# A change to a kernel

A Trainium2 kernel in Tile. Each change is traced through the code before it is run; then its result is given, and at the end why.

## The inputs

From the reference program:

~~~python
D_MODEL = 1024
BATCH = 1
SEQ = 2048
DEPTH = 1
DEC_BATCH = 1
DEC_SEQ = 2048
PAST_LEN = 128
HEAD_DIM = 64
N_HEADS = 8
N_KV_HEADS = 2
Q_PER_KV = N_HEADS // N_KV_HEADS
ATTN_WIDTH = N_HEADS * HEAD_DIM
KV_WIDTH = N_KV_HEADS * HEAD_DIM
N_FGROUPS = 8
FGROUP_DIM = 64
F_WIDTH = N_FGROUPS * FGROUP_DIM
MIX_WIDTH = ATTN_WIDTH + F_WIDTH
IN_WIDTH = ATTN_WIDTH + 2 * KV_WIDTH + ATTN_WIDTH + F_WIDTH + F_WIDTH
PLE_DIM = 256
GRID_W = 64
Q_BLOCK = 128
ROPE_THETA = 10000.0
EPS = 1e-6
kernel_name = "hybrid_gqa_fnet_encoder"
_drawn_inputs = setup_inputs
def setup_inputs(seed: int = 0) -> dict:
    key = jax.random.key(seed)
    ks = jax.random.split(key, 16)
    f32 = jnp.float32
    nrm = lambda k, shape, s: jax.random.normal(k, shape, f32) * s
    return {
        "x_prompt": nrm(ks[0], (BATCH, SEQ, D_MODEL), 1.0),
        "x_sample": nrm(ks[1], (DEC_BATCH, DEC_SEQ, D_MODEL), 1.0),
        "p_prompt": nrm(ks[2], (DEPTH, BATCH, SEQ, PLE_DIM), 1.0),
        "p_sample": nrm(ks[3], (DEPTH, DEC_BATCH, DEC_SEQ, PLE_DIM), 1.0),
        "g_norm": 1.0 + nrm(ks[4], (DEPTH, D_MODEL), 0.02),
        "w_in": nrm(ks[5], (DEPTH, D_MODEL, IN_WIDTH), D_MODEL ** -0.5),
        "g_q": 1.0 + nrm(ks[6], (DEPTH, HEAD_DIM), 0.02),
        "g_k": 1.0 + nrm(ks[7], (DEPTH, HEAD_DIM), 0.02),
        "w_fmix": nrm(ks[8], (DEPTH, N_FGROUPS, FGROUP_DIM, FGROUP_DIM), FGROUP_DIM ** -0.5),
        "w_out": nrm(ks[9], (DEPTH, MIX_WIDTH, D_MODEL), MIX_WIDTH ** -0.5),
        "g_ple": 1.0 + nrm(ks[10], (DEPTH, D_MODEL), 0.02),
        "w_ple_gate": nrm(ks[11], (DEPTH, D_MODEL, D_MODEL), D_MODEL ** -0.5),
        "w_ple": nrm(ks[12], (DEPTH, PLE_DIM, D_MODEL), PLE_DIM ** -0.5),
        "g_final": 1.0 + nrm(ks[13], (D_MODEL,), 0.02),
    }
def setup_inputs(seed=0):
    import zlib
    import numpy as np
    out = dict(_drawn_inputs(seed))
    spreads = {}
    factors = {'g_norm': 7.738,
     'g_q': 8.0,
     'g_k': 8.0,
     'g_ple': 64.0,
     'g_final': 7.503,
     'p_prompt': 2.987,
     'p_sample': 2.979,
     'w_ple_gate': 4.461,
     'w_ple': 2.982}
    for name, (base, spread) in spreads.items():
        noise = np.random.default_rng([zlib.crc32(name.encode()), seed]).standard_normal(out[name].shape)
        drawn = base * np.exp(spread * noise) if base else spread * noise
        out[name] = __import__('jax').numpy.asarray(drawn.astype(out[name].dtype))
    for name, factor in factors.items():
        out[name] = (out[name] * factor).astype(out[name].dtype)
    return out
~~~

## The kernel

This version passes the check below. Parts that the changes do not touch are left out, as marked.

~~~python
import math
from contextlib import ExitStack
import numpy as np
import concourse.bass as bass
import concourse.tile as tile
import concourse.bass_isa as bass_isa
from concourse import mybir
F32 = mybir.dt.float32
F16 = mybir.dt.float16
I32 = mybir.dt.int32
AF = mybir.ActivationFunctionType
ALU = mybir.AluOpType
AX = mybir.AxisListType
PSUM = bass.MemoryType.PSUM
SEQ = 2048
DM = 1024
NT = 16
# ... lines 18 to 20 left out
W_EXP = 14
# ... lines 22 to 36 left out
WHOLE = 2 * NT - 2
# ... lines 38 to 47 left out
def base_order():
    p = np.arange(64)
    order = np.zeros((NT, 128), int)
# ... lines 51 to 60 left out
def token_order():
    return base_order().reshape(2, NT // 2, 128).transpose(1, 0, 2).reshape(NT, 128)
def shape_constants():
    f = np.float32
    inv = (f(10000.0) ** (-np.arange(16, dtype=f) / f(16))).astype(f)
    row = np.repeat(np.arange(32, dtype=f), 64)
# ... lines 67 to 73 left out
    for t in range(1, 8):
        groups.append([t + 16 * i for i in range(4)] + [16 - t + 16 * i for i in range(4)])
# ... lines 76 to 89 left out
    def spectrum(g, tok):
# ... lines 91 to 93 left out
        mm = 128 - m if conj else m
        i, slot = (0, 1) if mm == 64 else (groups[g].index(mm), 0)
        sg = -1.0 if conj else 1.0
        for t in range(1, 8):
            a = 2 * np.pi * ((t * tok) % SEQ) / SEQ
            ev[2 * i + slot, t], od[2 * i + slot, t] = np.cos(a), np.sin(a)
            if mm not in (0, 64):
                ev[2 * i + 1, t], od[2 * i + 1, t] = sg * np.sin(a), -sg * np.cos(a)
        alt = (-1.0) ** ((tok + sg * -mm) // 128)
        if mm != 64:
            ev[i, 0], ev[8 + i, 0] = 1.0, alt
            if mm:
# ... lines 106 to 144 left out
class Build:
    def __init__(self, ctx, tc, a, y):
# ... lines 147 to 151 left out
        self.st = ep(tc.tile_pool(name="st", bufs=2))
        self.psF = ep(tc.tile_pool(name="psF", bufs=1, space=PSUM))
        self.psG = ep(tc.tile_pool(name="psG", bufs=2, space=PSUM))
        self.grouped, self.last_stores = False, nc.sync
# ... lines 156 to 162 left out
        self.qTd = [d(f"qTd{s}", (NT, 128, 8, 128), F16) for s in range(2)]
        self.kTd = [d(f"kTd{s}", (2, 128, NT // 2, 3, 128), F16) for s in range(2)]
        self.vd = [d(f"vd{s}", (2, 128, NT, 64), F32) for s in range(2)]
        self.gd = [d(f"gd{s}", (128, NT // 2, 512), F32) for s in range(2)]
        self.gxd = [d(f"gxd{s}", (64, EVEN), F32) for s in range(2)]
        self.gfd = [d(f"gfd{s}", (NT, 128, 512), F32) for s in range(2)]
        self.fod = [d(f"fod{s}", (NT, 128, 512), F32) for s in range(2)]
# ... lines 170 to 172 left out
    def bank(self):
        self.nx += 1
        if self.grouped:
            p, n = (self.psF, "ps_f") if self.psX is None else (self.psG, "ps_g")
        elif self.psX is not None and self.nx % 8 < 5:
            p, n = self.psX, "ps_x"
        else:
            p, n = (self.psF, "ps_f") if self.nx % (8 if self.psX is not None else 3) % 5 == 2 else (self.psG, "ps_g")
        return p.tile([128, 512], F32, name=n)
    def group_bank(self):
        p, n = (self.psX, "ps_x") if self.psX is not None else (self.psG, "ps_g")
        return p.tile([128, 512], F32, name=n)
    def defer(self, fn, first=False):
        if self.dq is None:
# ... lines 187 to 192 left out
        (self.d1 if first else self.dq).append(go)
        return tk
    def defer_slow(self, fn):
        if self.dq is None:
# ... lines 197 to 202 left out
        self.slow.append(go)
# ... lines 204 to 217 left out
    def after(self, ticket, more=0):
        while self.dq is not None and (ticket[0] is None or self.nflush <= ticket[0] + more):
# ... lines 220 to 222 left out
    def rsqrt(self, x, n, u="", e=None, st=None):
        st = st or self.st
        e = e or self.nc.vector
        tl = lambda m: st.tile([128, n], F32, name=f"rs{u}{n}_{m}", tag=f"rs{u}{n}_{m}", bufs=2)
        y, hx = tl("y"), tl("hx")
        e.tensor_scalar(out=y[:].bitcast(I32), in0=x.bitcast(I32), scalar1=-0.5, scalar2=float(0x5F3759DF),
                        op0=ALU.mult, op1=ALU.add)
        e.tensor_scalar(out=hx[:], in0=x, scalar1=-0.5, scalar2=None, op0=ALU.mult)
        for it in range(3):
            t, z = tl("t"), tl(f"z{it}")
# ... lines 233 to 235 left out
            w = z if it < 2 else tl("w")
            if e is self.nc.vector:
                e.scalar_tensor_tensor(out=w[:], in0=t[:], scalar=c, in1=y[:], op0=ALU.add, op1=ALU.mult)
            else:
                e.tensor_scalar(out=t[:], in0=t[:], scalar1=c, scalar2=None, op0=ALU.add)
                e.tensor_tensor(out=w[:], in0=t[:], in1=y[:], op=ALU.mult)
            if it == 2:
                e.tensor_tensor(out=z[:], in0=y[:], in1=w[:], op=ALU.add)
            y = z
        return y
    def pow2(self, name, m, exp):
        nc, st = self.nc, self.st
        mm = st.tile([128, 1], F32, name="p2_mm")
        nc.gpsimd.partition_all_reduce(mm[:], m, 128, bass_isa.ReduceOp.max)
        return self.pow2_all(name, mm, exp)
    def pow2_all(self, name, mm, exp):
        nc, st = self.nc, self.st
        p = st.tile([128, 1], F32, name="p2_p")
        nc.vector.tensor_scalar(out=p[:], in0=mm[:], scalar1=1e-30, scalar2=None, op0=ALU.max)
        nc.vector.tensor_scalar(out=p[:].bitcast(I32), in0=p[:].bitcast(I32), scalar1=0x7F800000,
                                scalar2=None, op0=ALU.bitwise_and)
        s = self.keep(name + "_s", [128, 1])
        i = self.keep(name + "_i", [128, 1])
        nc.vector.tensor_scalar(out=s[:].bitcast(I32), in0=p[:].bitcast(I32), scalar1=-1,
                                scalar2=(254 + exp) << 23, op0=ALU.mult, op1=ALU.add)
        nc.vector.tensor_scalar(out=i[:], in0=p[:], scalar1=2.0 ** -exp, scalar2=None, op0=ALU.mult)
        return s, i
    def scaled(self, name, ap, f):
        t = self.keep(name, [128, 1])
        self.nc.vector.tensor_scalar(out=t[:], in0=ap, scalar1=f, scalar2=None, op0=ALU.mult)
# ... lines 266 to 272 stand in the diff
        e = w[:, :EVEN].rearrange("p (h c) -> p h c", c=33)[:, :, 1:32]
        o = w[:, EVEN:].rearrange("p (h c) -> p h c", c=31)
        g.tensor_tensor(out=e, in0=e, in1=o, op=ALU.add)
        g.scalar_tensor_tensor(out=o, in0=o, scalar=-2.0, in1=e, op0=ALU.mult, op1=ALU.add)
    def weights(self, blocks, stage, ahead):
        nc, st = self.nc, self.st
        sl = {}
        def load(i):
            if i < 8 * len(blocks):
                _, src, cols, _, _ = blocks[i // 8]
                sl[i] = stage(i % 8, cols)
                nc.sync.dma_start(sl[i], src[i % 8 * 128:(i % 8 + 1) * 128, :])
        for i in range(ahead):
            load(i)
            yield "loaded" if i == 7 else 0.0
        for b, (name, src, cols, g, dest) in enumerate(blocks):
            mx = st.tile([128, 8], F32, name="w_mx")
            for k in range(8):
                if name == "f":
                    self.fold_cols(sl[8 * b + k])
                nc.vector.tensor_reduce(out=mx[:, k:k + 1], in_=sl[8 * b + k], op=ALU.max, axis=AX.X,
                                        apply_absolute_value=True)
                yield 0.0
            if g is not None:
                m2 = st.tile([128, 8], F32, name="w_m2")
                nc.vector.tensor_tensor(out=m2[:], in0=mx[:], in1=g[:], op=ALU.mult)
                mx = m2
            m1 = st.tile([128, 1], F32, name="w_m1")
            nc.vector.tensor_reduce(out=m1[:], in_=mx[:], op=ALU.max, axis=AX.X, apply_absolute_value=True)
            mm = st.tile([128, 1], F32, name="p2_mm")
            nc.gpsimd.partition_all_reduce(mm[:], m1[:], 128, bass_isa.ReduceOp.max)
            if name == "ga":
                nc.gpsimd.tensor_tensor(out=m1[:], in0=m1[:], in1=mm[:], op=ALU.add)
            yield 0.0
            s, i = self.pow2_all("w_" + name, mm, W_EXP)
            self.sc[name] = i
            if g is not None:
                gs = st.tile([128, 8], F32, name="w_gs")
# ... lines 311 to 313 left out
            for k in range(8):
                w = sl.pop(8 * b + k)
                f = gs[:, k:k + 1] if g is not None else s[:]
                nc.scalar.activation(dest[:, 0, k, :], w, AF.Copy, scale=f)
                nc.vector.scalar_tensor_tensor(out=dest[:, 1, k, :], in0=w, scalar=f, in1=dest[:, 0, k, :],
                                               op0=ALU.mult, op1=ALU.subtract)
                del w
                load(8 * b + k + ahead)
                yield "split" if k == 7 else 0.0
    def weights_far(self, specs, pool):
        nc, st = self.nc, self.st
# ... lines 325 to 337 left out
        for j, (w, k) in enumerate(slices):
            load(j + AH)
            nc.vector.tensor_reduce(out=mx[:, w, k:k + 1], in_=sl.pop(j)[:], op=ALU.max, axis=AX.X,
                                    apply_absolute_value=True)
            yield
        for w, (_, _, g) in enumerate(specs):
            if g is not None:
                nc.vector.tensor_tensor(out=mx[:, w], in0=mx[:, w], in1=g[:], op=ALU.mult)
        m, mm, p = [st.tile([128, n], F32, name=f"wf_{x}", bufs=1) for x in ("m", "mm", "p")]
        nc.vector.tensor_reduce(out=m[:], in_=mx[:], op=ALU.max, axis=AX.X, apply_absolute_value=True)
        nc.gpsimd.partition_all_reduce(mm[:], m[:], 128, bass_isa.ReduceOp.max)
# ... lines 349 to 351 left out
        nc.vector.tensor_scalar(out=p[:], in0=mm[:], scalar1=1e-30, scalar2=None, op0=ALU.max)
        nc.vector.tensor_scalar(out=p[:].bitcast(I32), in0=p[:].bitcast(I32), scalar1=0x7F800000,
                                scalar2=None, op0=ALU.bitwise_and)
        nc.vector.tensor_scalar(out=s[:].bitcast(I32), in0=p[:].bitcast(I32), scalar1=-1,
                                scalar2=(254 + W_EXP) << 23, op0=ALU.mult, op1=ALU.add)
        nc.vector.tensor_scalar(out=i[:], in0=p[:], scalar1=2.0 ** -W_EXP, scalar2=None, op0=ALU.mult)
        f = {}
        for w, (name, src, g) in enumerate(specs):
# ... lines 360 to 364 left out
            if g is not None:
# ... lines 366 to 369 left out
        yield
        for j, (w, k) in enumerate(slices):
            load(j + len(slices) + AH)
            x = sl.pop(j + len(slices))
            o = pool.tile([128, 2, 512], F16, name="w_o", tag="w2k", bufs=self.nw2k)
            nc.scalar.activation(o[:, 0, :], x[:], AF.Copy, scale=f[w, k])
            nc.vector.scalar_tensor_tensor(out=o[:, 1, :], in0=x[:], scalar=f[w, k], in1=o[:, 0, :],
                                           op0=ALU.mult, op1=ALU.subtract)
            nc.sync.dma_start(self.wd[specs[w][0]][:, :, k, :], o[:])
            yield
    def embed_rows(self, pool):
        nc, st = self.nc, self.st
        src = [self.a[n].rearrange("a o (t r) d -> r (a o t) d", t=NT) for n in ("p_prompt", "p_sample")]
        self.ptd = nc.dram_tensor("ptd", (2 * NT, 128, 4, 128), F16, kind="Internal").ap()
        self.pb = self.keep("pb", [128, 2 * NT])
        tl = {}
        def load(i):
            if i < NT:
# ... lines 388 to 415 stand in the diff
            nc.sync.dma_start(self.ptd[2 * i:2 * i + 2].rearrange("t p k r -> p t k r"), pT[:])
            del x, hl, pT
    def transpose_hl(self, hl, out):
        self.nc.sync.dma_start_transpose(out.rearrange("p b k r -> p (b k) r"), hl[:].rearrange("p b c -> p (b c)"))
    def mm(self, ps, lhs, rhs, n=512, ks=8):
        i = 0
        for k in range(ks):
            for ia, ib in SPLIT3:
                self.nc.tensor.matmul(ps, lhs(ia, k), rhs(ib, k), start=(i == 0), stop=(i == 3 * ks - 1))
                i += 1
            if k + 1 < ks:
                yield 3 * n / 2400
        yield 3 * n / 2400
    def load_dft1x(self, pool, dma):
        self.dft1x = pool.tile([128, 5, 64], F32, name="dft1x", bufs=1)
        dma(self.dft1x[:], self.a["c_dft1"][1:6, :, :64].rearrange("v p c -> p v c"))
    def setup(self, tmp):
        nc, a = self.nc, self.a
# ... lines 434 to 448 left out
    def setup2(self, tmp):
        nc, a, st = self.nc, self.a, self.st
        self.gqk = []
        for n in ("g_q", "g_k"):
            gb = self.gb[n]
            m = st.tile([128, 1], F32, name="g_m")
            nc.vector.tensor_reduce(out=m[:], in_=gb[:], op=ALU.max, axis=AX.X, apply_absolute_value=True)
# ... lines 456 to 464 left out
            self.gqk.append(t)
    def channel_map(self, pool):
        nc, a = self.nc, self.a
        tl = lambda n, *s: pool.tile(list(s), F32, name=n, tag="w2k", bufs=self.nw2k)
        m12, wf = tl("m12", 64, 4, 128), tl("wfm", 64, 8, 64)
        bd = [tl("bd", 128, 512) for _ in range(2)]
# ... lines 471 to 485 left out
    def scales(self):
        st = self.st
# ... lines 488 to 509 left out
    def scales3(self):
        for n in ("pg0", "pg1"):
            self.sc["h_" + n] = self.scaled("h_" + n, self.sc[n][:], 0.5 / U_SC)
        for n in ("wp0", "wp1"):
            h = self.scaled("h_" + n, self.sc[n][:], 0.5 * 2.0 ** -W_EXP)
            self.sc["p_" + n] = self.keep("p_" + n, [128, 2 * NT])
            self.nc.vector.tensor_scalar(out=self.sc["p_" + n][:], in0=self.pb[:], scalar1=h[:], scalar2=None,
                                         op0=ALU.mult)
    def xrow(self, s, t):
        v = self.a["x_prompt" if s == 0 else "x_sample"]
        return v.rearrange("o (t r) d -> t (o r) d", t=NT)[t]
    def project(self, P, PU, W, early, later, wkv, wq, wf, wgf, wga, bg, mid):
        nc, st = self.nc, self.st
        CH, NC = 2, NT // 2
# ... lines 524 to 527 left out
        X, SU, R, HL, U, Z, QN, T1, QS, VL, RT, PQ, PK, KD, KS = ({} for _ in range(15))
        stores, stores_next = [], []
        ok = lambda j: j is not None and 0 <= j < n
# ... lines 531 to 539 left out
        def load_x(i, tt):
# ... lines 541 to 543 left out
                X.setdefault(i, []).append(x)
        def sq_u(i):
            SU[i] = st.tile([128, CH], F32, name="n_su", bufs=3)
            for tt in range(CH):
                j = P.tile([128, 2 * DM], F16, name="jk", tag="sq", bufs=1)
                nc.scalar.activation(j[:, :DM], X[i][tt][:], AF.Square, accum_out=SU[i][:, tt:tt + 1])
# ... lines 550 to 553 left out
        def newton(iq, iu, sq):
            ms = P.tile([128, 11 * CH], F32, name="n_ms", bufs=2)
            q, u = ms[:, :10 * CH].rearrange("p (t h) -> p t h", t=CH), ms[:, 10 * CH:]
            if sq is not None:
                ss = P.tile([128, CH, 10], F32, name="q_ss", bufs=2)
                nc.vector.tensor_reduce(out=ss[:], in_=sq[:], op=ALU.add, axis=AX.X)
                for m, sl, _, _ in heads:
                    nc.vector.tensor_scalar(out=q[:, :, sl], in0=ss[:, :, sl], scalar1=self.sc["ms_" + m][:],
                                            scalar2=EPS, op0=ALU.mult, op1=ALU.add)
            else:
                nc.vector.memset(ms[:, :10 * CH], 1.0)
            if iu is not None:
                nc.vector.tensor_scalar(out=u, in0=SU.pop(iu)[:], scalar1=1.0 / DM / U_SC ** 2,
                                        scalar2=EPS / U_SC ** 2, op0=ALU.mult, op1=ALU.add)
            else:
                nc.vector.memset(u, 1.0)
            r = self.rsqrt(ms[:], 11 * CH, "q", st=P)
            if iu is not None:
                R[iu] = r[:, 10 * CH:]
            if sq is not None:
# ... lines 574 to 579 left out
        def hi_u(i):
            HL[i] = []
            for tt in range(CH):
                hl = PU.tile([128, 2, DM], F16, name="hl", bufs=2)
                nc.scalar.activation(hl[:, 0, :], X[i][tt][:], AF.Copy, scale=R[i][:, tt:tt + 1])
                HL[i].append(hl)
        def lo_u(i, tt):
# ... lines 587 to 591 left out
            nc.vector.scalar_tensor_tensor(out=hl[:, 1, :], in0=X[i][tt][:], scalar=R[i][:, tt:tt + 1],
                                           in1=hl[:, 0, :], op0=ALU.mult, op1=ALU.subtract)
            self.transpose_hl(hl, uc[:, tt])
            if tt == 1:
                del X[i], HL[i], R[i]
        def mm_q(i, tt):
            PQ[i, tt] = self.bank()
            uc = U[i]
            self.drain(self.mm(PQ[i, tt][:], lambda b, k: uc[:, tt, b, k, :], lambda b, k: W["q"][:, b, k, :]))
        def mm_kv(i, tt):
            PK[i, tt] = self.bank()
            uc = U[i]
            self.drain(self.mm(PK[i, tt][:, :256], lambda b, k: uc[:, tt, b, k, :], lambda b, k: W["kv"][:, b, k, :],
                               256))
        def mm_tile(i, tt):
            s, c = steps[i]
            t = c * CH + tt
            if tt == 0:
                Z[i] = (P.tile([128, CH, 10, 64], F32, name="z", bufs=2),
                        P.tile([128, CH, 2, 64], F32, name="vs", bufs=2))
            z, vs = Z[i]
            if (i, tt) not in PQ:
                mm_q(i, tt)
                mm_kv(i, tt)
            pq, pkv = PQ.pop((i, tt)), PK.pop((i, tt))
            nc.scalar.activation(z[:, tt, 0:8, :], v3(pq[:]), AF.Copy)
            nc.scalar.activation(z[:, tt, 8:10, :], v3(pkv[:, 0:128]), AF.Copy)
            nc.scalar.activation(vs[:, tt], v3(pkv[:, 128:256]), AF.Copy, scale=V_SC)
# ... lines 620 to 627 stand in the diff
            QN[i] = qn = P.tile([128, CH, 10, 64], F32, name="qn", bufs=1)
            nc.gpsimd.tensor_tensor(out=qn[:], in0=Z[i][0][:], in1=rs[:].unsqueeze(3).to_broadcast([128, CH, 10, 64]),
                                    op=ALU.mult)
            T1[i] = t1 = P.tile([128, CH, 10, 64], F32, name="t1", bufs=2)
            rt = RT[i]
            for _, sl, nh, g in heads:
                nc.gpsimd.tensor_tensor(out=t1[:, :, sl, :], in0=qn[:, :, sl, :],
                                        in1=rt[:, g, :, 0:64].unsqueeze(2).to_broadcast([128, CH, nh, 64]),
                                        op=ALU.mult)
            del Z[i]
        def rope_q(i):
            qn, t1, rt = QN.pop(i), T1[i], RT.pop(i)
            t2 = P.tile([128, CH, 10, 64], F32, name="t2", bufs=1)
            r5 = lambda ap: ap.rearrange("p h (a b c) -> p h a b c", a=2, b=2)
            for _, sl, nh, g in heads:
                for tt in range(CH):
                    gv = rt[:, g, tt, 64:128].rearrange("p (a b c) -> p a b c", a=2, b=2)
                    for b in range(2):
# ... lines 646 to 649 left out
            nc.gpsimd.tensor_tensor(out=t1[:], in0=t1[:], in1=t2[:], op=ALU.add)
# ... lines 651 to 664 left out
        def lo_q(i):
# ... lines 666 to 676 left out
            for tt in range(CH):
# ... lines 678 to 680 left out
                stores_next.append(lambda t=t, qT=qT: self.last_stores.dma_start(self.qTd[s][t], qT[:]))
# ... lines 682 to 684 left out
            stores_next.append(lambda: self.last_stores.dma_start(self.kTd[s][:, :, c].rearrange("v p y r -> p v y r"), kT[:]))
        def sweep_part(us):
            while us > 0 and sweeps:
                try:
                    us -= next(sweeps[0])
                    if done:
                        done.append(True)
# ... lines 692 to 695 left out
                except StopIteration:
                    del sweeps[0]
        sweeps, done = [], []
        UF, FT, FS = {}, {}, {}
        def fold_u(i, h):
            FT[h] = P.tile([128, CH, 512], F32, name="f_t", tag="t2", bufs=1)
            x = lambda b: U[i][:, :, b, 4 * h:4 * h + 4, :].rearrange("p t k r -> p t (k r)")
            nc.gpsimd.tensor_tensor(out=FT[h][:], in0=x(0), in1=x(1), op=ALU.add)
        def fold_s(i, h):
            x = FT.pop(h)
            FS[h] = P.tile([128, 2, 512], F32, name="f_s", tag="sq", bufs=1)
            for y, op in enumerate((ALU.add, ALU.subtract)):
# ... lines 708 to 711 left out
            o = lambda b: UF[i][:, :, b, 4 * h:4 * h + 4, :].rearrange("p y k r -> p y (k r)")
            x = FS.pop(h)
            nc.scalar.activation(o(0), x[:], AF.Copy)
            nc.vector.tensor_tensor(out=o(1), in0=x[:], in1=o(0), op=ALU.subtract)
        folds = lambda i: ok(i) and steps[i][1] > 0
        def append(i):
            sweeps.append(self.sweep_chunk(*steps[i], U.pop(i), UF, i, P, self.WF))
        def make_u(i, iq=None):
            sq = square_z(iq) if iq is not None else None
            rs = newton(iq, i, sq)
            hi_u(i)
            for tt in range(CH):
                lo_u(i, tt)
            if iq is not None:
                norm_q(iq, rs)
        def until(g, word):
            while next(g) != word:
# ... lines 729 to 734 stand in the diff
                load_rope(i - 1)
            stores, stores_next = stores_next, []
            for f in stores:
# ... lines 738 to 745 stand in the diff
                rope_q(i - 2)
            rs = None
            if ok(i - 1) or ok(i + 2):
                rs = newton(i - 1 if ok(i - 1) else None, i + 2 if ok(i + 2) else None, sq)
            if ok(i):
                mm_tile(i, 0)
            if ok(i):
                sweep_part(4.0)
                VL.pop((i, 0))()
                sweep_part(4.0)
            if ok(i - 1):
                norm_q(i - 1, rs)
            if folds(i):
                fold_u(i, 0)
                fold_s(i, 0)
                fold_u(i, 1)
                sweep_part(8.0)
# ... lines 763 to 766 left out
            sweep_part(1000.0 if i < n else (6.0, 9.0, 5.0, 100.0)[i - n])
            if ok(i + 2):
                hi_u(i + 2)
                for tt in range(CH):
                    lo_u(i + 2, tt)
            if ok(i + 4):
                load_x(i + 4, 1)
            if ok(i - 2):
                hi_q(i - 2)
            if ok(i):
                mm_tile(i, 1)
                append(i)
            if ok(i + 3):
                sq_u(i + 3)
            if i == n - 3:
                early()
            if i == n:
                later()
# ... lines 785 to 794 stand in the diff
                next(g)
        both(load_x, 0)
        until(wkv, "loaded")
        some(wq, 5)
        sq_u(0)
        newton(None, 0, None)
        hi_u(0)
        some(wkv, 3)
        both(lo_u, 0)
        until(wq, "loaded")
        both(load_x, 1)
        until(wkv, "split")
        both(mm_kv, 0)
        until(wf, "loaded")
        sq_u(1)
        some(wq, 9)
        newton(None, 1, None)
        until(wq, "split")
# ... lines 813 to 827 left out
        VL.pop((0, 0))()
        VL.pop((0, 1))()
# ... lines 830 to 839 left out
        for tt in range(CH):
            VL.pop((1, tt))()
        some(wga, 9)
        append(0)
# ... lines 844 to 846 left out
        for f in stores_next:
            f()
        del stores_next[:]
# ... lines 850 to 864 left out
        append(1)
        done.append(True)
# ... lines 867 to 871 left out
    def sweep_f(self, s, c, uc, UF, i, pool, W):
# ... lines 873 to 877 left out
        def out(ps):
            F.append(w2k("ft"))
            nc.scalar.activation(F[-1][:], ps[:], AF.Copy, scale=self.sc["inv_f"][:])
# ... lines 881 to 914 left out
        else:
            for tt in range(CH):
                ps = self.bank()
                yield from self.mm(ps[:], lambda b, k: uc[:, tt, b, k, :], lambda b, k: W["f"][:, b, k, :])
                out(ps)
        for tt in range(CH):
            t = c * CH + tt
            ps = self.bank()
            yield from self.mm(ps[:], lambda b, k: uc[:, tt, b, k, :], lambda b, k: W["gf"][:, b, k, :])
# ... lines 924 to 927 left out
    def sweep_ga(self, s, c, uc, pool, W):
# ... lines 929 to 932 left out
        for r in range(4):
            ps = self.bank()
            yield from self.mm(ps[:, :n], lambda b, k: W["ga"][:, b, k, r * 128:(r + 1) * 128],
                               lambda b, k: uc[:, :, b, k, :], n)
            gt = w2k("gat")
            def more(r=r, gt=gt):
                nc.vector.tensor_reduce(out=self.tmax[s][:, c * 4 + r:c * 4 + r + 1], in_=gt[:, :n], op=ALU.max,
                                        axis=AX.X, apply_absolute_value=True)
                nc.gpsimd.dma_start(self.agd[s][1, r * 128:(r + 1) * 128, c * n:(c + 1) * n], gt[:, :n])
            self.silu2(gt[:, :n], ps[:, :n], self.sc["h_ga"], w2k("th"), more)
    def silu2(self, out, z, half, th, then):
        nc = self.nc
        n = out.shape[-1]
        nc.scalar.activation(th[:, :n], z, AF.Tanh, scale=half[:])
        self.defer(lambda: nc.vector.scalar_tensor_tensor(out=out, in0=th[:, :n], scalar=1.0, in1=z,
                                                          op0=ALU.add, op1=ALU.mult), True)
# ... lines 949 to 957 left out
    def fourier2(self, pool, hook):
# ... lines 959 to 968 left out
        (C, G), X, GF, todo = self.F0, {}, {}, []
# ... lines 970 to 972 left out
        def load_g(t):
# ... lines 974 to 976 left out
            if t % 8 == 0:
                X[t] = w2k("g_in")
                nc.sync.dma_start(X[t][0:64, :EVEN], self.gxd[t // 8])
# ... lines 980 to 993 left out
        def mix(t, fT, fx):
            fo = [w2k("fo") for _ in range(2)]
            for y in (1, 0):
                ps = self.bank()
                x = fx if y else None
                for b, (v, _, h) in enumerate(CHB):
                    if v == y:
                        sl = slice(64 * h[0], 64 * h[-1] + 64)
                        nc.tensor.matmul(ps[:, sl], fT[:, b, :], self.bd[:, y, sl], start=h[0] == 0 or x is None,
                                         stop=x is None,
                                         skip_group_check=True)
                for b in range(3 if x is not None else 0):
# ... lines 1006 to 1013 left out
            def both():
                for y in range(2):
                    nc.vector.tensor_tensor(out=fo[y][:], in0=ps[:], in1=fo[1][:],
                                            op=ALU.subtract if y else ALU.add)
                    nc.gpsimd.tensor_tensor(out=fo[y][:], in0=fo[y][:], in1=GF.pop((t, y))[:], op=ALU.mult)
            def fin():
                for y in range(2):
                    c = 2 * (t % 8) + y
                    nc.vector.tensor_reduce(out=self.fmax[t // 8][:, c:c + 1], in_=fo[y][:], op=ALU.max,
                                            axis=AX.X, apply_absolute_value=True)
# ... lines 1024 to 1036 left out
        for n, t in enumerate(BLOCKS):
# ... lines 1038 to 1041 left out
            g, c, gx = G.pop(t), C.pop(t), X.pop(t, None)
# ... lines 1043 to 1045 left out
            for i in range(2):
                ps = self.bank()
                bs = [b for b in range(5) if CHB[b][0] == i]
                for j, b in enumerate(bs):
                    o, e = ps[:, j * 128:(j + 1) * 128], EVEN * i + CHB[b][1]
                    last = gx is None or i > 0
# ... lines 1052 to 1054 left out
                nc.scalar.activation(fT[:, bs[0]:bs[-1] + 1, :],
                                     ps[:, :128 * len(bs)].rearrange("p (r d) -> p r d", d=128),
                                     AF.Copy, scale=self.sc["h_gf"][:])
# ... lines 1058 to 1061 left out
                if u is not None:
                    yield u
            if t % 8 == 0:
# ... lines 1065 to 1072 left out
                nc.scalar.activation(fx[:], ps[:, :384].rearrange("p (r d) -> p r d", d=128), AF.Copy,
                                     scale=self.sc["h_gf"][:])
# ... lines 1075 to 1078 left out
    def unit_order(self):
        units = []
        for s in range(2):
            a, b = [[(s, kv, t) for t in range(NT)] for kv in range(2)]
            head, tail = (a[:LAG], []) if s else ([], b[NT - LAG:])
            a, b = a[len(head):], b[:NT - len(tail)]
# ... lines 1085 to 1088 left out
    def attention(self, kvp):
        nc, st = self.nc, self.st
# ... lines 1091 to 1093 left out
        kt, vt, Q, P, O, MX, ACC, AT, M4, S, MR, AR = ({} for _ in range(12))
# ... lines 1095 to 1103 left out
        def load_v(s, kv):
            for b in range(2):
                v = kvp.tile([128, 8, 64], F32, name=f"v{kv}", bufs=2)
                nc.sync.dma_start(v[:], self.vd[s][kv][:, 8 * b:8 * b + 8])
# ... lines 1108 to 1117 left out
        def scores(u, j):
# ... lines 1119 to 1130 left out
            for e in range(2):
                nc.scalar.activation(p[:, e, :], S[u][e][:], AF.Exp, scale=self.sc["s_scale"][:])
            if j == 1:
                ACC[u] = pool.tile([128, 2, 512], F32, name="acc", bufs=2)
                nc.gpsimd.tensor_tensor(out=ACC[u][:], in0=P[u, 0][:], in1=p[:], op=ALU.add)
            elif j > 1:
                nc.gpsimd.tensor_tensor(out=ACC[u][:], in0=ACC[u][:], in1=p[:], op=ALU.add)
            if j == 7:
                acc, AR[u] = ACC.pop(u), pool.tile([128, 2, 512], F16, name="acc_h", bufs=1)
                nc.gpsimd.tensor_tensor(out=acc[:, 0, :], in0=acc[:, 0, :], in1=acc[:, 1, :], op=ALU.add)
                nc.gpsimd.tensor_copy(AR[u][:, 0, :], acc[:, 0, :])
                nc.gpsimd.tensor_tensor(out=AR[u][:, 1, :], in0=acc[:, 0, :], in1=AR[u][:, 0, :], op=ALU.subtract)
                del Q[u], S[u]
                if u == last[s, kv]:
                    for b in range(2):
                        del kt[s, kv, b]
        def maxima(u, k, first=False):
            s, kv, t = units[u]
            h, half = k // 2, k % 2
            if first:
                ps = [self.psX.tile([128, 512], F32, name="ps_x")[:] for _ in range(2)]
            else:
                pm = self.psM.tile([128, 1024], F32, name="ps_m")
                ps = [pm[:, c * 512:(c + 1) * 512] for c in range(2)]
            for c in range(2):
                sl = slice(64 * c, 64 * c + 64)
                nc.tensor.matmul(ps[c], Q[u][0][sl, h, :], kt[s, kv, half][sl, :, 0, :], start=True, stop=True)
# ... lines 1158 to 1164 stand in the diff
                nc.vector.reduce_max(MX[u][:, h, half, c:c + 1], x, axis=AX.X)
            if k < 7:
                return
            mx = MX.pop(u)
            m = st.tile([128, 4], F32, name="a_m4", bufs=2)
            nc.vector.tensor_reduce(out=m[:], in_=mx[:].rearrange("p h a b -> p h (a b)"), op=ALU.max, axis=AX.X)
            M4[u] = m
        def negate(u):
            m = M4.pop(u)
            nc.scalar.activation(nm[:].rearrange("p h (e c) -> p e h c", e=2)[:, :, :, 0],
                                 m[:].unsqueeze(1).to_broadcast([128, 2, 4]), AF.Copy, scale=-1.0 / K_ONE)
        def max_rows(u):
            MR[u] = mr = kvp.tile([128, 4, 128], F16, name="mr", bufs=1)
            nc.sync.dma_start_transpose(mr[:], nm[:].rearrange("p h c -> p (h c)"))
        def pv(u, j0):
            s, kv, t = units[u]
            if j0 == 0:
# ... lines 1182 to 1190 left out
            if j0 + PVG == 8:
                if u == last[s, kv]:
                    for b in range(2):
                        del vt[s, kv, b]
                AT[u] = at = pool.tile([128, 2, 128], F32, name="at", bufs=2)
                nc.scalar.activation(at[:].rearrange("p c q -> p (c q)"), o, AF.Copy, scale=self.sc["a_scale"][:])
                del O[u]
# ... lines 1198 to 1203 left out
        def divide(u, r):
# ... lines 1205 to 1209 left out
            def store():
                nc.sync.dma_start(self.agd[s][0, kv * 256:(kv + 1) * 256, t * 128:(t + 1) * 128].rearrange(
                    "(c p) q -> p c q", p=128), at[:])
                self.passed.add((s, kv, t))
            self.defer(store)
# ... lines 1215 to 1261 left out
                    max_rows(u + 1)
                if u > 0:
                    ps = self.bank()
                    sums(u - 1, ps[:, 0:256])
                    divide(u - 1, ps[:, 0:256])
            heavy = (g - 1) % PVG == PVG - 1 and 0 <= g - 1 < 8 * n
            if heavy:
                self.run_slow(1 if j else 2)
                pv((g - 1) // 8, (g - 1) % 8 - PVG + 1)
            yield 0 if heavy else RATE if g >= 8 * n // 2 else 1 if g > FIRST else SLOW
    def mix_max(self, s, m):
        nc = self.nc
        nc.vector.tensor_reduce(out=m[:, 0:1], in_=self.tmax[s][:], op=ALU.max, axis=AX.X)
        nc.vector.tensor_reduce(out=m[:, 1:2], in_=self.vmax[s][:], op=ALU.max, axis=AX.X)
        nc.vector.tensor_reduce(out=m[:, 2:3], in_=self.fmax[s][:], op=ALU.max, axis=AX.X)
    def mix_scale(self, s, mm):
        nc, st = self.nc, self.st
# ... lines 1279 to 1285 stand in the diff
    def mix(self, s, out):
        nc, st = self.nc, self.st
        m = self.small.tile([128, 64], F32, name="mx4", bufs=1)
        nc.gpsimd.memset(m[:], 0.0)
        yield from self.after(self.defer(lambda: self.mix_max(s, m)))
        ps = self.bank()
        nc.tensor.matmul(ps[0:64, 0:128], m[:], self.ident[:], start=True, stop=True)
        r, mm = [st.tile([128, 4], F32, name=f"mx4{b}", bufs=1) for b in "rs"]
        nc.vector.memset(r[:], 0.0)
        nc.vector.tensor_reduce(out=r[0:64, 0:1], in_=ps[0:64, 0:128], op=ALU.max, axis=AX.X)
        nc.vector.tensor_scalar(out=m[:], in0=self.ident[:, 0:64], scalar1=r[:, 0:1], scalar2=None, op0=ALU.mult)
        yield from self.after([self.nflush])
        ps = self.bank()
        for e in range(2):
            nc.tensor.matmul(ps[64 * e:64 * e + 64, 0:64], self.ones[:], m[:], start=True, stop=True)
        nc.vector.tensor_copy(mm[:, 0:3], ps[:, 0:3])
        yield None
        yield from self.after(self.defer(lambda: out.append(self.mix_scale(s, mm))))
    def outp(self, pool0, ow, open_pool):
        nc, st = self.nc, self.st
        N2 = 2 * NT
        yv = [self.y[s].rearrange("o (t r) d -> t (o r) d", t=NT) for s in range(2)]
        X, M, PT, HT, IN, TK, TM = ({} for _ in range(7))
        ok = lambda t: 0 <= t < N2
        def load(t):
            ag = pool0.tile([128, 3, 4, 128], F32, name="ag", bufs=1)
            IN[t] = ag
            d = self.agd[t // NT].rearrange("a (k p) c -> a p k c", p=128)[:, :, :, t % NT * 128:(t % NT + 1) * 128]
            return [
                lambda: nc.sync.dma_start(ag[:, 0], d[0]),
                lambda: nc.sync.dma_start(ag[:, 2], d[1]),
                lambda: nc.sync.dma_start(ag[:, 1].rearrange("p k q -> p (k q)"), self.fod[t // NT][t % NT]),
# ... lines 1318 to 1321 left out
        def load_x(t):
            X[t] = pool.tile([128, DM], F32, name="h", bufs=4)
            nc.sync.dma_start(X[t][:], self.xrow(t // NT, t % NT))
        def split(t):
            ag = IN.pop(t)[:, 0:2].rearrange("p a k q -> p (a k) q")
            msc = mix[t // NT][0]
# ... lines 1328 to 1330 left out
            nc.scalar.activation(mh[:, 0], ag, AF.Copy, scale=msc[:])
            turn = lambda b: nc.sync.dma_start_transpose(fT[:, b], mh[:, b, 4:8, :].rearrange("p k q -> p (k q)"))
            turn(0)
            def low():
# ... lines 1335 to 1337 left out
            return self.defer_slow(low)
# ... lines 1339 to 1341 left out
        def out1(t, n):
            mh, fT = M[t]
            def fin(ps):
                x = X[t]
                nc.vector.scalar_tensor_tensor(
                    out=x[:, n * 512:(n + 1) * 512], in0=ps[:], scalar=mix[t // NT][1][n][:],
                    in1=x[:, n * 512:(n + 1) * 512], op0=ALU.mult, op1=ALU.add)
            return (lambda b, k: mh[:, b, k, :] if k < 4 else fT[:, b, k - 4, :],
                    lambda b, k: ow[f"wo{n}"][b][:, k, :], fin)
        def out3(t, n):
            hT = HT[t]
            def fin(ps):
                sl = slice(n * 512, (n + 1) * 512)
                th = pool.tile([128, 512], F32, name="th", bufs=1)
                nc.scalar.activation(th[:], ps[:], AF.Tanh, scale=self.sc[f"h_pg{n}"][:])
                x, h = X[t], self.sc[f"p_wp{n}"][:, t:t + 1]
                def products():
                    pp = self.bank()
                    self.drain(self.mm(pp[:], lambda b, k: PT[t][:, 2 * b + k, :], lambda b, k: wp[n][:, b, k, :],
                                       ks=2))
                    def last():
                        nc.vector.scalar_tensor_tensor(out=pp[:], in0=th[:], scalar=1.0, in1=pp[:], op0=ALU.add,
                                                       op1=ALU.mult)
                        nc.vector.scalar_tensor_tensor(out=x[:, sl], in0=pp[:], scalar=h, in1=x[:, sl],
                                                       op0=ALU.mult, op1=ALU.add)
                    nonlocal ticket
                    ticket = TK[t] = self.defer(last)
                return products
# ... lines 1370 to 1376 stand in the diff
                up = (self.group_bank(), *up, not started)
                started.append(True)
# ... lines 1379 to 1386 stand in the diff
                    yield us
# ... lines 1388 to 1393 stand in the diff
                yield 1.48
        def end(more):
            if more is not None:
                todo.append(more)
                yield from embed()
        def halves(up, low):
            i = n = 0
            for k in range(8):
                for ia, ib in SPLIT3:
                    for g, sl, a, z in ((up, slice(0, 64), i == 0, False), (low, slice(64, 128), False, i == 23)):
                        if g is not None:
                            nc.tensor.matmul(g[0][:], g[1](ia, k)[sl], g[2](ib, k)[sl], start=a, stop=z,
                                             skip_group_check=True)
                    i += 1
                    if i in STOPS:
                        yield 0.216 * (i - n)
                        n = i
                        yield from embed(i >= 18)
            yield from self.after(ticket)
            n = self.nflush
            more = low[3](low[0]) if low is not None else None
            yield 0.216 * (24 - STOPS[-1])
            yield from end(more)
            if self.dq is not None and self.nflush == n:
                yield None
        def square(t, u, ss):
# ... lines 1420 to 1423 left out
            nc.scalar.activation(sq, X[t][:], AF.Square, accum_out=ss[:, u:u + 1])
        def norm(ss, t):
            ms = st.tile([128, 2], F32, name="h_ms")
            e = nc.vector if self.dq is None or t == 0 else nc.gpsimd
            e.tensor_scalar(out=ms[:], in0=ss[:], scalar1=1.0 / DM, scalar2=EPS, op0=ALU.mult, op1=ALU.add)
            r = self.rsqrt(ms[:], 2, "h", e)
            q = st.tile([128, 1], F32, name="h_r")
            e.tensor_scalar(out=q[:], in0=r[:, 0:1], scalar1=U_SC, scalar2=None, op0=ALU.mult)
            return q, r
        def out4(t, r):
            x = X.pop(t)
            def fin():
                last = t == N2 - 1
                for i in range(1 + last):
# ... lines 1438 to 1440 left out
                    (nc.sync if last else nc.gpsimd).dma_start(yv[t // NT][t % NT][:, sl], x[:, sl])
            return self.defer_slow(fin)
        def out2(t, q):
            hl = pool.tile([128, 2, DM], F16, name="h_hl", bufs=1)
            HT[t] = hT = pool.tile([128, 2, 8, 128], F16, name="hT", bufs=2)
            x = X[t]
            nc.scalar.activation(hl[:, 0, :], x[:], AF.Copy, scale=q[:])
# ... lines 1448 to 1456 left out
        def ready(t):
            while not self.passed.issuperset((t // NT, kv, t % NT) for kv in range(2)):
                yield None
        def prep(t):
# ... lines 1461 to 1464 left out
            if t == NT // 2:
# ... lines 1466 to 1469 left out
            tm.append(split(t))
# ... lines 1471 to 1476 left out
        def poll():
            while due and (self.dq is None or self.nflush >= due[0][0]):
# ... lines 1479 to 1484 left out
        def middle(t):
            q = r = None
            ss = st.tile([128, 2], F32, name="h_ss")
            if not (ok(t) and ok(t - 2)):
                nc.gpsimd.memset(ss[:], 1.0)
            if ok(t - 2):
# ... lines 1491 to 1495 left out
            if ok(t):
# ... lines 1497 to 1499 left out
            def late():
# ... lines 1501 to 1503 left out
                if ok(t):
                    tk[t] = out2(t, q)
                if ok(t - 2):
                    t4[t - 2] = out4(t - 2, r)
            due.append((self.nflush + (4 if t else 1), late))
            if self.dq is None:
# ... lines 1510 to 1527 left out
        for t in range(N2 + 2):
            pr = prep(t + 1) if ok(t + 1) else iter(())
            if ok(t):
# ... lines 1531 to 1536 left out
            if ok(t - 1):
# ... lines 1538 to 1541 left out
            if ok(t - 1):
                yield from along(slot(out3(t - 1, 1), t >= WHOLE), pr)
            if ok(t + 1):
                if ok(t - 3):
# ... lines 1546 to 1552 left out
    def interleave(self, att, fill, total, steps):
        budget, done, n, live = 0.0, 0.0, float(steps), True
        self.dq = []
        for share in att:
# ... lines 1557 to 1560 left out
            while budget > 0 and live:
# ... lines 1562 to 1566 left out
                if us is None:
# ... lines 1568 to 1574 left out
    def run(self):
# ... lines 1576 to 1580 left out
        with pool("psA", 5, space=PSUM) as self.psX, pool("A", side="right") as A:
            with pool("A1", side="right") as A1:
# ... lines 1583 to 1602 left out
                def places(tags):
                    slots = [(tag, n, m, j, i) for i, (tag, n, m) in enumerate(tags) for j in range(m)]
                    def stage(k, cols):
# ... lines 1606 to 1609 left out
                        if j == m - 1:
                            del held[tag, i]
# ... lines 1612 to 1651 left out
        def fill():
            self.nw2k = NW
            self.small = C0 = fill_stack.enter_context(pool("C0", side="right"))
            with pool("B", side="right") as B:
# ... lines 1656 to 1667 left out
                def hook(n=1):
                    calls.append(n)
# ... lines 1670 to 1733 left out
~~~

## The check

Each version is built for the chip and then run in the instruction-level simulator with its race detector on. The run must end, and the outputs must be finite and agree with the reference within bounds. A version can fail by a data race, a semaphore race, a deadlock, NaN or inf, wrong values, a read of memory that it has not written, or a refusal by the build. The simulator fills memory that was never written with NaN and refuses most reads of bytes that still belong to an earlier tile. Tile gives a tile its slot at its first write; tiles of one tag take their slots in the order in which the code first writes them, while other ready work may be reordered; a deadlock over slots is found when the kernel is built.

## Change 1, to the kernel above

~~~diff
--- before.py
+++ after.py
@@ -266,7 +266,7 @@
         return t
     def mul1(self, name, a, b):
         t = self.keep(name, [128, 1])
-        self.nc.vector.tensor_tensor(out=t[:], in0=a, in1=b, op=ALU.mult)
+        self.nc.vector.tensor_scalar(out=t[:], in0=a, scalar1=b, scalar2=None, op0=ALU.mult)
         return t
     def fold_cols(self, w):
         g = self.nc.vector
@@ -388,28 +388,36 @@
                 tl[i] = pool.tile([128, 2, 256], F32, name="p_in", tag="w2k", bufs=self.nw2k)
                 j = 2 * i % NT
                 nc.sync.dma_start(tl[i][:], src[2 * i // NT][:, j:j + 2, :])
+        def scale(i):
+            x, b = tl[i], self.pb[:, 2 * i:2 * i + 2]
+            nc.vector.tensor_reduce(out=b, in_=x[:], op=ALU.max, axis=AX.X, apply_absolute_value=True)
+            nc.vector.tensor_scalar(out=b, in0=b, scalar1=1e-30, scalar2=None, op0=ALU.max)
+            nc.vector.tensor_scalar(out=b.bitcast(I32), in0=b.bitcast(I32), scalar1=0x7F800000,
+                                    scalar2=None, op0=ALU.bitwise_and)
+            f = st.tile([128, 2], F32, name="p_f", bufs=2)
+            nc.vector.tensor_scalar(out=f[:].bitcast(I32), in0=b.bitcast(I32), scalar1=-1,
+                                    scalar2=(254 + W_EXP) << 23, op0=ALU.mult, op1=ALU.add)
+            fs[i] = f
+        fs = {}
         load(0)
         yield
         load(1)
         yield
+        scale(0)
+        yield
         for i in range(NT):
             load(i + 2)
-            x, b = tl.pop(i), self.pb[:, 2 * i:2 * i + 2]
-            nc.vector.tensor_reduce(out=b, in_=x[:], op=ALU.max, axis=AX.X, apply_absolute_value=True)
-            nc.vector.tensor_scalar(out=b, in0=b, scalar1=1e-30, scalar2=None, op0=ALU.max)
-            nc.vector.tensor_scalar(out=b.bitcast(I32), in0=b.bitcast(I32), scalar1=0x7F800000,
-                                    scalar2=None, op0=ALU.bitwise_and)
-            f = st.tile([128, 2], F32, name="p_f")
-            nc.vector.tensor_scalar(out=f[:].bitcast(I32), in0=b.bitcast(I32), scalar1=-1,
-                                    scalar2=(254 + W_EXP) << 23, op0=ALU.mult, op1=ALU.add)
-            yield
+            x, f = tl.pop(i), fs.pop(i)
             hl = pool.tile([128, 2, 2, 256], F16, name="p_hl", tag="w2k", bufs=self.nw2k)
             for t in range(2):
                 nc.scalar.activation(hl[:, t, 0, :], x[:, t, :], AF.Copy, scale=f[:, t:t + 1])
             yield
+            if i + 1 < NT:
+                scale(i + 1)
             for t in range(2):
                 nc.vector.scalar_tensor_tensor(out=hl[:, t, 1, :], in0=x[:, t, :], scalar=f[:, t:t + 1],
                                                in1=hl[:, t, 0, :], op0=ALU.mult, op1=ALU.subtract)
+            yield
             pT = pool.tile([128, 2, 4, 128], F16, name="p_T", tag="w2k", bufs=self.nw2k)
             nc.sync.dma_start_transpose(pT[:].rearrange("p t k r -> p (t k) r"), hl[:].rearrange("p t b c -> p (t b c)"))
             yield
@@ -620,8 +628,11 @@
             def late():
                 nc.vector.tensor_reduce(out=self.vmax[s][:, t:t + 1], in_=pkv[:, 128:256], op=ALU.max, axis=AX.X,
                                         apply_absolute_value=True)
-                stores_next.append(lambda: nc.sync.dma_start(
-                    self.vd[s][:, :, t, :].rearrange("v p d -> p v d"), vs[:, tt]))
+                store = lambda: nc.sync.dma_start(self.vd[s][:, :, t, :].rearrange("v p d -> p v d"), vs[:, tt])
+                if i < 2:
+                    stores_next.append(store)
+                else:
+                    store()
             VL[i, tt] = late
         def norm_q(i, rs):
             rope_tables(i)
@@ -729,6 +740,10 @@
                 pass
         def iteration(i):
             nonlocal stores, stores_next
+            if ok(i - 1) and i > 2:
+                VL.pop((i - 1, 1))()
+            if i == n + 3:
+                self.last_stores = nc.gpsimd
             if ok(i + 4):
                 load_x(i + 4, 0)
             if ok(i - 1):
@@ -738,8 +753,6 @@
                 f()
             del stores[:]
             sq = square_z(i - 1) if ok(i - 1) else None
-            if ok(i - 1) and i > 2:
-                VL.pop((i - 1, 1))()
             if ok(i - 3):
                 lo_q(i - 3)
             if ok(i - 2):
@@ -785,10 +798,6 @@
             if i == n + 3:
                 self.drain(bg)
                 self.drain(self.ahead)
-                self.last_stores = nc.gpsimd
-                for f in stores_next:
-                    f()
-                del stores_next[:]
         both = lambda f, i: [f(i, tt) for tt in range(CH)]
         def some(g, k):
             for _ in range(k):
@@ -1158,7 +1167,7 @@
             if k == 0:
                 MX[u] = st.tile([128, 4, 2, 2 if first else 1], F32, name="a_mx", tag=f"a_mx{int(first)}", bufs=2)
                 if first:
-                    nc.gpsimd.memset(MX[u][:], -3e38)
+                    nc.vector.memset(MX[u][:], -3e38)
             if first:
                 yield
             for c, x in enumerate(ps if first else [pm[:]]):
@@ -1279,7 +1288,7 @@
         b = st.tile([128, 1], F32, name="mxb")
         nc.vector.tensor_scalar(out=b[:], in0=mm[:, 0:1], scalar1=mm[:, 1:2], scalar2=self.sc["a_bound"][:],
                                 op0=ALU.mult, op1=ALU.mult)
-        nc.vector.tensor_tensor(out=b[:], in0=b[:], in1=mm[:, 2:3], op=ALU.max)
+        nc.vector.tensor_scalar(out=b[:], in0=b[:], scalar1=mm[:, 2:3], scalar2=None, op0=ALU.max)
         sc, inv = self.pow2_all(f"mix{s}", b, W_EXP)
         iv = [self.mul1(f"mixo{s}{n}", inv[:], self.sc[f"wo{n}"][:]) for n in range(2)]
         return sc, iv
@@ -1370,7 +1379,7 @@
             return (lambda b, k: hT[:, b, k, :], lambda b, k: ow[f"pg{n}"][b][:, k, :], fin)
         def slot(up, whole):
             low = held.pop() if held else None
-            if low is not None and (low[4] or whole):
+            if low is not None and low[4]:
                 j = st.tile([128, 1], F32, name="seen")
                 nc.vector.tensor_copy(j[:], low[0][:, 0:1])
             if up is not None and not whole:
@@ -1379,8 +1388,6 @@
                 held.append(up)
                 yield from halves(up, low)
                 return
-            if low is not None:
-                yield from halves(None, low)
             if up is not None:
                 ps = self.group_bank()
                 for i, us in enumerate(self.mm(ps[:], up[0], up[1])):
@@ -1388,6 +1395,8 @@
                     yield from embed(i >= 6)
                 yield from self.after(ticket)
                 yield from end(up[2](ps))
+            if low is not None:
+                yield from halves(None, low)
         def embed(now=False):
             if todo and (now or self.dq is None or self.step % 8 in (1, 2, 7)):
                 todo.pop()()
~~~

### Trace

1. The hunks in order.
- a. `mul1`: `tensor_tensor` becomes `tensor_scalar` with `b` as a pointer scalar, all [128,1] fp32.
- b. `embed_rows`: the scale code moves into `scale(i)` and runs one trip ahead. It touches `pb`, tag `p_f` (bufs=2), `tl` (tag `w2k`) and the yields.
- c. `late`: the store of `vs` to `vd` is issued at once for i ≥ 2.
- d. `iteration`: `VL.pop((i-1,1))()` moves to the top, and `last_stores = nc.gpsimd` is set at the top of i = n+3.
- e. The old place of that pop is removed.
- f. The flush of `stores_next` at the end of i = n+3 is removed.
- g. The memset of `MX` moves from GpSimd to VectorE.
- h. `mix_scale`: the max becomes `tensor_scalar` with `mm[:, 2:3]`.
- i. `slot`: the "seen" read drops `or whole`, and `halves(None, low)` moves behind the whole group. Both touch the PSUM tiles of `group_bank`.

2. Hunks a, g, h. `inv[:]`, `self.sc[...][:]` and `mm[:, 2:3]` are fp32 [128,1] in SBUF, so each is a legal pointer scalar and the value per partition is the same. `mm[:, 0:3]` is written by the `tensor_copy` in `mix` before `mix_scale` runs. `MX` is an SBUF tile, and its next writer, `reduce_max`, is on VectorE too; Tile tracks the two writes.

3. Hunk b. Does `scale(i)` read a loaded tile? `scale(0)` follows `load(0)`. Trip 0 issues `load(2)`, pops `tl[0]` and `fs[0]`, and `scale(1)` reads `tl[1]`, which is loaded. Trip 7 calls `scale(8)` on `tl[8]`, loaded on trip 6. Trip 15 skips the call through `i + 1 < NT`, and `load(17)` is empty. Are two `p_f` slots enough? On trip i, f(i) and f(i+1) are live. f(i+1) takes the slot of f(i-1), whose last reader, the low-part `scalar_tensor_tensor`, was traced on trip i-1. `scale` takes no `w2k` tile. Yields per trip stay three (the first one moves behind the low part), and one is added in the prologue. The consumer of the generator is left out; `self.drain(bg)` suggests no fixed count but does not show it. All 32 columns of `pb` are still written.

4. Hunks c, d, e. Is `vs[:, tt]` written before the immediate store? The line `activation(vs[:, tt], ..., scale=V_SC)` in `mm_tile` precedes the creation of `late`. `VL[i-1, 1]` is made by `mm_tile(i-1, 1)` at the end of iteration i-1, so it exists at the top of iteration i. Index 0 and 1 are popped in the prologue with i < 2 and still queue. For index 2, `VL.pop((2,0))` stores at once in iteration 2, and `VL.pop((2,1))` at the top of iteration 3. At i = n the pop of (n-1, 1) runs since `ok(n-1)`. The store waits on the ScalarE copy, which depends only on earlier traced work, so the SyncE queue cannot close a cycle here. Each `vd` slice is stored once. The read of `pkv` holds no bank longer.

5. Hunk f. Are the last stores lost? `lo_q(i-3)` is the last producer of `stores_next`, and it runs last at i = n+2 for index n-1. At i = n+3, `stores, stores_next = stores_next, []` takes those lambdas and runs them. `ok(n)` is false, so nothing is queued afterwards, and the removed flush met an empty list. The lambdas read `self.last_stores` when called, so they now go out on the GpSimd queue: plain F16 to F16 copies into `qTd` and `kTd`, without transpose, which is legal there. The indentation of the swap shows at iteration level.

6. Hunk i, the case `low` held, `whole` true. `WHOLE` = 30, and `slot(out3(t-1, 1), t >= WHOLE)` is the printed call; the other calls are left out. The case arises once, at the switch from halved to whole groups. After it `held` is empty. Old order: finish `low`, run its `fin`, then take a bank for `up`. New order: take `ps = self.group_bank()` while `low[0]` is still open, run 24 matmuls, run `up[2](ps)`, then finish `low`.

7. Do the accumulation bits survive? The Trainium skill, PSUM — Partial Sum Buffer, states that a first matmul clears bits only in its own bank. `ps` and `low[0]` are two live tiles in different banks, so the open half sum keeps its bits. In `halves(None, low)` the lower rows add with `start=False` and stop at i == 23.

8. Do the banks suffice? `psX` is scoped to pool block A, so in the output phase `group_bank` presumably gives `ps_g`, bufs=2; the lines that reset `psX` are left out. `low[0]` holds one slot. If so, `ps` needs the other, held by the group finished in the previous slot, whose `fin` was traced at the end of that `halves`. This equals the count in `halves(up, low)`, two live. With `grouped` set and `psX` None, `products` takes `ps_f`, a separate tag guarded by `after(ticket)`. Where `grouped` is set is left out. No cycle shows in the printed lines.

9. Does the order of the `fin` calls matter? The two groups are neighbours in the slot sequence. out1 halves n = 0, 1 write disjoint columns of `X[t]`, and so do out3 halves; groups of different t use different tiles. The danger is a consumer traced between: `low`'s `fin` still runs before `slot` returns, as before, so code after the slot sees both. Inside the slot, `up`'s matmuls read `hT` or `mh` and `fT`, which come from `out2` and `split`. If `up` were out3 of the tile that `low` finishes, `HT[t]` would be needed before that. That needs `middle(t)` after both out1 parts, which cannot lie inside one slot, and `out3` fetches `HT[t]` at call time, before `slot` starts. `along(..., pr)` interleaves `prep(t+1)`.

10. `todo` and `ticket`. `end(up[2](ps))` queues `products` and may not run it at once. `halves` then calls `embed(i >= 18)` at its stops, which forces it if a stop lies at 18 or later (`STOPS` is left out), the same mechanism as in ordinary slots. `after(ticket)` then waits for that deferred `last` before `low[3]` rewrites `th` (bufs=1). The reader of the old `th` is therefore traced first. One consequence remains: `low`'s `products` can now be the pending one at slot exit, and `TK[t]` is overwritten by whichever runs last, while deferred items appear to run in queue order.

11. The dropped "seen" read. It is a VectorE read of the open bank between the two halves. The Trainium skill, PSUM — Partial Sum Buffer, warns that matmuls from different row tiles must not write one bank together. Rows 0:64 of `low` were written in the previous slot and rows 64:128 follow. Formerly they were adjacent at the switch, so the read forced a wait. Now 24 full matmuls into another bank stand between them, and the Trainium skill, TensorE: Matmul & The Clock Gate, states that matmuls start and end in program order. On the chip the upper half has ended. Whether the race detector accepts that distance without a semaphore is not shown; `low[4]`, true only for the first group, keeps the read where nothing separates the halves. With `up` None and `whole` true the halves would be adjacent, but the callers are left out.

12. Weighing. No certain fault appears. The riskiest access is the lower-row write into `low[0]` without the "seen" read, closed by the full group `self.mm(ps[:], up[0], up[1])` placed before it. Second are the slot and `todo` order at the switch. The forecast is a pass, with a bank conflict as the main alternative.

Verdict before the run: it passes the check (chance of passing: 70 in 100).

### Result

The version failed with a data race.

~~~text
PsumBankConflict: PSUM bank conflict (core 0): PE WRITE(ps_g_28549) and the earlier PE WRITE(ps_g_28549) both use PSUM bank 2, partitions 0-31, and nothing orders them: the earlier instruction is PE instruction #32396 and engine PE is only synchronized with PE instructions through #32284. PSUM collision: two Tensor Engine matmuls from different row tiles (stationary operands at SBUF partitions 0 and 64, tiling mode 64x128) write the same PSUM bank quadrant (partitions 0-127 and 0-127) without ordering. The PE array runs different row tiles of one tiling mode concurrently; on trn2 this is NRT error 1004 (PSUM_COLLISION) at 4 or more fp32 columns per matmul and silently wrong sums at 1-2 columns.
Prior Instruction I-28604 :  PE Matmult out=[dt.float32@ps_g_28549_set:[[512, 128], [1, 512]]] in=[dt.float16@w_pg1_9737_set+3584:[[8192, 64], [1, 512]], dt.float16@hT_28252_set+1920:[[2048, 64], [1, 128]]] start_tensor_calc=False stop_tensor_calc=False tile_size=(64, 128) tile_position=(0, 0) ldweights=False 
Current Instruction I-28666 :  PE Matmult out=[dt.float32@ps_g_28549_set:[[512, 128], [1, 512]]] in=[dt.float16@w_pg1_9737_set+524288:[[8192, 64], [1, 512]], dt.float16@hT_28252_set+131072:[[2048, 64], [1, 128]]] start_tensor_calc=False stop_tensor_calc=False tile_size=(64, 128) tile_position=(64, 0) ldweights=False 
~~~

## Trying a fix

Step 11 names it: PE #32396 ends the rows-0 half of `ps_g_28549`, the rows-64 half follows, and PE is synchronized only through #32284. Queue order across the whole group is no wait. Restoring `or whole` supplies one through VectorE; the new order of groups stays.

~~~diff
--- before.py
+++ after.py
@@ -1380,5 +1380,5 @@
         def slot(up, whole):
             low = held.pop() if held else None
-            if low is not None and low[4]:
+            if low is not None and (low[4] or whole):
                 j = st.tile([128, 1], F32, name="seen")
                 nc.vector.tensor_copy(j[:], low[0][:, 0:1])
~~~

The copy into `seen` waits for the last rows-0 matmul, and the first rows-64 matmul of `halves(None, low)` must wait for that copy, so PE is synchronized past #32396. No PSUM tile is added. The read precedes the whole group, and its wait depends only on earlier matmuls, so no cycle arises. What remains is the switched order: the products of `low` run later, likely still before their consumer, though left-out lines decide that. Chance of passing: 85 in 100.

The patched version passed the check.

The run confirms that restoring `or whole` clears the conflict; the patched version was not run on a chip. It cures the fault with a real wait and gives up only the narrowed condition; the new order of groups stays. No hunk was tested alone. "ends the rows-0 half" is likely, not shown: `SPLIT3` is left out, and the offsets prove k = 7 and the pair (1, 0), not that this pair comes last.

## Why change 1 failed

The rule, from the message and the Trainium skill, PSUM — Partial Sum Buffer: matmuls of different row tiles of one tiling mode that write the same bank and quadrant need a wait or an explicit drain between them. Before the change, `low[4] or whole` let the VectorE read of `low[0]` wait for the upper write, and the lower write waited for that read.

Harm on a chip is unsettled: the Trainium skill, TensorE: Matmul & The Clock Gate, reports matmuls ending in program order.

The trace in hindsight. Step 11 reached the right pair and left it open: "Whether the race detector accepts that distance without a semaphore is not shown". Step 12 then called it "closed by the full group". That took program order and distance for a wait, although the PSUM page cited in step 11 leaves this ordering to software. Step 11's "On the chip the upper half has ended" also assumed that the group stays between the halves in the issued order; no run shows it. Step 11 read `low[4]` by distance as well, but in an ordinary slot `halves` itself traces only two matmuls between the last upper and the first lower matmul of a group, so distance is not what orders those.

The diff showed the loss: `or whole` was the only printed guard for `halves(None, low)`, and nothing was added in its place. No step looked for a wait chain from the last upper matmul to the first lower one.

The message confirms `ps_g` for `low[0]` (step 8). The second concern, slot and `todo` order, stands unchanged in the patched version, which passed.

To carry over. When a change moves either row-tile half of a PSUM accumulation or narrows the condition on a dummy read of that bank, name the wait that still links the last write of one row tile to the first write of the other. Program order on the Tensor Engine alone did not count as ordering for this check.
